# A change to a kernel

A Trainium2 kernel in Tile. Each change is traced through the code before it is run; then its result is given, and at the end why.

## The inputs

From the reference program:

~~~python
D_MODEL = 2048
BATCH = 1
SEQ = 256
DEPTH = 2
HEAD_DIM = 64
SGU_WIDTH = D_MODEL // 2
N_SGU_HEADS = SGU_WIDTH // HEAD_DIM
SGU_HEAD_DIM = SGU_WIDTH // N_SGU_HEADS
CHUNK = 128
ATTN_WIDTH = D_MODEL - SGU_WIDTH
N_Q_HEADS = ATTN_WIDTH // HEAD_DIM
N_KV_HEADS = 4
GROUP = N_Q_HEADS // N_KV_HEADS
WINDOW = 128
BLOCK = 128
NUM_BUCKETS = 32
MAX_DISTANCE = 128
IN_WIDTH = 2 * SGU_WIDTH + N_Q_HEADS * HEAD_DIM + 2 * N_KV_HEADS * HEAD_DIM
D_FF = -(-8 * D_MODEL // (3 * 256)) * 256
EPS = 1e-6
NEG_INF = -1e30
kernel_name = "hybrid_sgu_swa_sink_trunk"
_drawn_inputs = setup_inputs
def setup_inputs(seed: int = 0) -> dict:
    key = jax.random.key(seed)
    ks = jax.random.split(key, 20)
    f32 = jnp.float32
    nrm = lambda k, shape, sc: jax.random.normal(k, shape, f32) * sc
    gain = lambda k, shape: 1.0 + 0.02 * jax.random.normal(k, shape, f32)
    return {
        "x": jax.random.normal(ks[0], (BATCH, SEQ, D_MODEL), f32),
        "rel_bias": nrm(ks[1], (NUM_BUCKETS, N_Q_HEADS), 0.1),
        "norm1_g": gain(ks[2], (DEPTH, D_MODEL)),
        "w_in": nrm(ks[3], (DEPTH, D_MODEL, IN_WIDTH), D_MODEL ** -0.5),
        "sgu_norm_g": gain(ks[4], (DEPTH, N_SGU_HEADS, SGU_HEAD_DIM)),
        "sgu_w": nrm(ks[5], (DEPTH, N_SGU_HEADS, CHUNK, CHUNK), CHUNK ** -0.5),
        "sgu_b": gain(ks[6], (DEPTH, N_SGU_HEADS, CHUNK)),
        "q_norm_g": gain(ks[7], (DEPTH, HEAD_DIM)),
        "k_norm_g": gain(ks[8], (DEPTH, HEAD_DIM)),
        "sinks": nrm(ks[9], (DEPTH, N_Q_HEADS), 0.5),
        "out_norm_a": gain(ks[10], (DEPTH, SGU_WIDTH)),
        "out_norm_b": gain(ks[11], (DEPTH, ATTN_WIDTH)),
        "w_out": nrm(ks[12], (DEPTH, D_MODEL, D_MODEL), D_MODEL ** -0.5),
        "norm2_g": gain(ks[13], (DEPTH, D_MODEL)),
        "w_gate": nrm(ks[14], (DEPTH, D_MODEL, D_FF), D_MODEL ** -0.5),
        "w_up": nrm(ks[15], (DEPTH, D_MODEL, D_FF), D_MODEL ** -0.5),
        "w_down": nrm(ks[16], (DEPTH, D_FF, D_MODEL), D_FF ** -0.5),
    }
def setup_inputs(seed=0):
    import zlib
    import numpy as np
    out = dict(_drawn_inputs(seed))
    spreads = {}
    factors = {'sgu_norm_g': 7.437,
     'sgu_b': 4.959,
     'q_norm_g': 4.72,
     'k_norm_g': 4.646,
     'out_norm_a': 3.962,
     'out_norm_b': 3.755,
     'norm2_g': 3.852,
     'sinks': 5.55}
    for name, (base, spread) in spreads.items():
        noise = np.random.default_rng([zlib.crc32(name.encode()), seed]).standard_normal(out[name].shape)
        drawn = base * np.exp(spread * noise) if base else spread * noise
        out[name] = __import__('jax').numpy.asarray(drawn.astype(out[name].dtype))
    for name, factor in factors.items():
        out[name] = (out[name] * factor).astype(out[name].dtype)
    return out
~~~

## The kernel

This version passes the check below.

~~~python
import itertools
import math
from contextlib import ExitStack
import numpy as np
import concourse.bass as bass
import concourse.tile as tile
from concourse import mybir
from concourse.masks import make_identity
from concourse._compat import with_exitstack
F32 = mybir.dt.float32
F32R = mybir.dt.float32r
BF16 = mybir.dt.bfloat16
AF = mybir.ActivationFunctionType
ALU = mybir.AluOpType
AX = mybir.AxisListType
PSUM = bass.MemoryType.PSUM
P = 128
D = 2048
SEQ = 256
NTOK = SEQ // P
L = 2
HD = 64
NH = 16
NKV = 4
GRP = NH // NKV
WIN = 128
NBUCKET = 32
MAXDIST = 128
SW = 1024
DFF = 5632
NB = 512
KT = D // P
EPS = 1e-6
NEG = -1e30
NI = 3584 // NB
NFF = DFF // NB
ND = D // NB
S_BLOCKS = (1, 2, 3, 4, 5, 6, 7, 8, 9, 10)
GU_BLOCKS = tuple(b for b in range(NFF) if b not in S_BLOCKS)
CHUNK = (2, 3)
ACT_TILES = 8
HALVES = 30 * len(S_BLOCKS)
STD_UNITS = 8 * NFF + 16 * len(GU_BLOCKS)
TAIL = 16
WARM = 12
UNIT_AT = ((8, 11, 14, 17, 20, 24), (8, 11, 14, 17, 21, 25))
KV_NORM = (31, 0)
KV_T = (8, 6)
V_NORM = ((12, 2), (0, 0))
U_GATED = ((1, 1), (1, 1))
Q_PACE = (1.5, 1)
GAP = (4.5, 2.5)
Q_STEPS = 30
Q_FROM = 8
Q_UNITS = (20, 24)
Q1_AT = 6
Q_T = (((4, 6), (6, 9)), ((4, 6), (4, 7)))
SPATIAL_AT = (((8, 10), (9, 11)), ((6, 9), (7, 10)))
U_AT = (((5, 8), (2, 4)), ((3, 7), (2, 3)))
END_AT = (((22, 26), (30, 32)), ((22, 27), (31, 33)))
S_OUT = (False, True)
EXT_A_WAIT = 0.5
FF_FIRST = 5
EXT_AT = (6.5, 8, 11, 13, 16, 18, 21.5, 24)
MASK_AFTER = ((5, 5), (4, 4))
GATE_LOAD = ((24, 29), (5, 15))
PARTS = (
    "a0 a0 a1 a1 a0 a0 a1 a1 a2 a2 a2 a2 a3 a3 a3 a3 b0 b0 b1 b1 b0 b0 b1 b1 b2 b2 b2 b2 b3 b3 b3 b3",
    "a0 a0 s a0 s a0 a1 s a1 s a1 s a1 s b0 s b0 s b0 s b0 s b1 s b1 s b1 s b1 s b2 b2 b2 b2 b3 b3 b3 b3",
)
C_G1 = 0
C_G2 = C_G1 + KT
C_GA = C_G2 + KT
C_GB = C_GA + KT // 2
C_SB = C_GB + KT // 2
C_SK = C_SB + NH
C_QG = C_SK + NH
C_KG = C_QG + 1
C_L = C_KG + 1
@with_exitstack
def trunk(ctx, tc, x, xt, w_in, w_q, w_out, w_oa, w_gate, w_up, w_down, sgu_w, sgu_g, consts,
          band, out):
    nc = tc.nc
    cp = ctx.enter_context(tc.tile_pool(name="cp", bufs=1))
    wp = ctx.enter_context(tc.tile_pool(name="wp", bufs=1))
    tp = ctx.enter_context(tc.tile_pool(name="tp", bufs=8))
    zp = ctx.enter_context(tc.tile_pool(name="zp", bufs=8))
    ap = ctx.enter_context(tc.tile_pool(name="ap", bufs=2))
    sp = ctx.enter_context(tc.tile_pool(name="sp", bufs=4))
    pa = ctx.enter_context(tc.tile_pool(name="pa", bufs=5, space=PSUM))
    pd = ctx.enter_context(tc.tile_pool(name="pd", bufs=2, space=PSUM))
    pm = ctx.enter_context(tc.tile_pool(name="pm", bufs=1, space=PSUM))
    def f(t):
        return t.bitcast(F32)
    def raw_load(src, parts=1):
        raw = wp.tile([P, 2, NB], F32, tag="raw", name="raw", bufs=8)
        n = 2 // parts
        for i in range(parts):
            nc.sync.dma_start(raw[:, i * n : (i + 1) * n, :], src[:, i * n : (i + 1) * n, :])
        return raw
    def split2(raw):
        wh = wp.tile([P, 2, NB], F32R, tag="wh", name="wh", bufs=5)
        wl = wp.tile([P, 2, NB], F32R, tag="wl", name="wl", bufs=4)
        step = 2 if clock[0] > 1 else 1
        for j in range(0, 2, step):
            src = raw[:, j : j + step, :]
            nc.scalar.copy(wh[:, j : j + step, :], src)
            nc.vector.tensor_tensor(
                wl[:, j : j + step, :], src, f(wh[:, j : j + step, :]), ALU.subtract
            )
        return wh, wl
    clock = [0]
    serial = itertools.count()
    pending = []
    def later(delay, fn):
        pending.append((clock[0] + delay, next(serial), fn))
    def tick(w=1.0):
        clock[0] += w
        due = sorted((e for e in pending if e[0] <= clock[0]), key=lambda e: e[:2])
        pending[:] = [e for e in pending if e[0] > clock[0]]
        for e in due:
            e[2]()
    def new_acc(pool=pa, tag="acc"):
        return [pool.tile([P, NB], F32, tag=tag, name=f"{tag}{t}") for t in range(NTOK)]
    turns = itertools.count()
    solo = [False]
    few = [False]
    def small_ps(shape, name):
        if solo[0]:
            return pm.tile(shape, F32, tag="sm", name=name)
        homes = ((pm, "sm"), (pd, "dacc"), (pd, "dacc"), (pa, "acc"))
        pool, tag = homes[next(turns) % (3 if few[0] else 4)]
        return pool.tile(shape, F32, tag=tag, name=name)
    def mm3(acc, ah, al, wh, wl, first, last, again=False):
        nc.tensor.matmul(acc, ah, wh, start=first, stop=False, skip_group_check=again)
        nc.tensor.matmul(acc, ah, wl, start=False, stop=False, skip_group_check=again)
        nc.tensor.matmul(acc, al, wh, start=False, stop=last, skip_group_check=again)
    def unit(src, acts, acc, first, last, again=False):
        raw = raw_load(src, 2 if clock[0] < 4 else 1)
        wh, wl = split2(raw)
        for j in range(2):
            act, aj = acts[j]
            for t in range(NTOK):
                ts = slice(t * P, (t + 1) * P)
                mm3(
                    acc[t], act[:, 0, aj, ts], act[:, 1, aj, ts], wh[:, j, :], wl[:, j, :],
                    first and j == 0, last and j == 1, again,
                )
        tick()
    def product(srcs, pairs, *pool):
        acc = new_acc(*pool)
        n = len(srcs)
        for i, src in enumerate(srcs):
            unit(src, [(pairs[i], 0), (pairs[i], 1)], acc, i == 0, i == n - 1)
            yield
        return acc
    def run(steps, each=lambda: None):
        while True:
            try:
                next(steps)
            except StopIteration as e:
                return e.value
            each()
    cst = cp.tile([P, L, C_L], F32, tag="cst", name="cst")
    nc.sync.dma_start(cst, consts)
    junk = zp.tile([P, NB], BF16, tag="z", name="junk")
    nc.vector.memset(junk, 1.0)
    heat = small_ps([P, NB], "heat")
    for i in range(WARM):
        nc.tensor.matmul(heat, junk[:, :P], junk, start=i == 0, stop=i == WARM - 1)
    mhalf = cp.tile([P, 16], F32, tag="mhalf", name="mhalf")
    nc.vector.memset(mhalf, -0.5)
    tab = cp.tile([P, 16], F32, tag="tab", name="tab")
    nc.scalar.activation(tab, mhalf, AF.Gelu)
    ident = cp.tile([P, P], F32, tag="ident", name="ident")
    make_identity(nc, ident)
    def small(shape, name):
        return sp.tile(shape, F32, tag=name, name=name)
    anchor = [None]
    def inv_rms(ss, n, width):
        ms = small([P, n], f"ms{n}")
        nc.vector.tensor_scalar(ms, ss, 1.0 / width, EPS, ALU.mult, ALU.add)
        r = small([P, n], f"ir{n}")
        anchor[0] = nc.gpsimd.tensor_tensor(r, ms, mhalf[:, :n], ALU.pow)
        return r
    def split_gain(ps, lay, col, tag):
        pair = tp.tile([P, 2, 2, SEQ], F32R, tag=tag, name=tag)
        for j in range(2):
            g = cst[:, lay, col + j : col + j + 1]
            nc.scalar.activation(pair[:, 0, j, :], ps[:, j, :], AF.Copy, scale=g)
            nc.vector.scalar_tensor_tensor(
                pair[:, 1, j, :], ps[:, j, :], g, f(pair[:, 0, j, :]), ALU.mult, ALU.subtract
            )
        return pair
    def transpose_pair(blocks, ps=None):
        ps = small_ps([P, 2, SEQ], "ps_t") if ps is None else ps
        for j in range(2):
            for t in range(NTOK):
                nc.tensor.transpose(
                    ps[:, j, t * P : (t + 1) * P], blocks[t][:, j * P : (j + 1) * P], ident
                )
        return ps
    def sum_sq(dst, src):
        void = zp.tile([P, NB], BF16, tag="z", name="void")
        nc.scalar.activation(void[:, : src.free_size()], src, AF.Square, accum_out=dst)
    def finish_rms(ss, width):
        tot = small([P, NTOK], "tot")
        nc.vector.tensor_reduce(tot, ss, AX.X, ALU.add)
        r = inv_rms(tot, NTOK, width)
        return [r[:, t : t + 1] for t in range(NTOK)]
    def head_inv(zs, n, then, gap=1.5):
        sqs = []
        for z in zs:
            sq = zp.tile([P, NB], F32, tag="z", name="sq")
            nc.scalar.activation(sq[:, : n * HD], z, AF.Square)
            sqs.append(sq)
        def power():
            ss = small([P, NTOK * n], f"hs{n}")
            for t, sq in enumerate(sqs):
                nc.vector.tensor_reduce(
                    ss[:, t * n : (t + 1) * n],
                    sq[:, : n * HD].rearrange("p (h d) -> p h d", d=HD), AX.X, ALU.add,
                )
            r = inv_rms(ss, NTOK * n, HD)
            later(gap, lambda: then([r[:, t * n : (t + 1) * n] for t in range(NTOK)]))
        later(1, power)
    def bc(a, n):
        return a.unsqueeze(2).to_broadcast([P, a.shape[1], n])
    xres = cp.tile([P, NTOK, D], F32, tag="xres", name="xres")
    pairs1 = []
    ss1 = small([P, NTOK, ND], "ss4")
    def gained(ps, lay, col):
        g = zp.tile([P, 2, SEQ], F32, tag="z", name="g")
        for j in range(2):
            nc.scalar.activation(
                g[:, j, :], ps[:, j, :], AF.Copy, scale=cst[:, lay, col + j : col + j + 1]
            )
        return g
    def extend(g, pool, tag, ext, wait=1, e=None):
        q = g.rearrange("p j (t c) -> p (j t) c", t=NTOK)
        e = zp.tile([P, 4, P], F32, tag="z", name="e") if e is None else e
        nc.vector.tensor_tensor(
            e[:, 0:2, :], q[:, 0::3, :], q[:, 1:2, :].to_broadcast([P, 2, P]), ALU.subtract
        )
        nc.vector.scalar_tensor_tensor(
            e[:, 2, :], e[:, 0, :], -1.0, q[:, 3, :], ALU.mult, ALU.subtract
        )
        nc.vector.scalar_tensor_tensor(
            e[:, 3, :], e[:, 2, :], -1.0, q[:, 2, :], ALU.mult, ALU.subtract
        )
        def split():
            x = pool.tile([P, 2, 4, P], F32R, tag=tag, name="ext", bufs=8)
            nc.scalar.copy(x[:, 0], e)
            nc.vector.tensor_tensor(x[:, 1], e, f(x[:, 0]), ALU.subtract)
            ext.append(x)
        later(wait, split)
    def combine(ps, lay, col, ext):
        g = gained(ps, lay, col)
        pair = tp.tile([P, 2, 2, SEQ], F32R, tag="hT", name="hT")
        nc.scalar.copy(pair[:, 0], g)
        nc.vector.tensor_tensor(pair[:, 1], g, f(pair[:, 0]), ALU.subtract)
        extend(g, ap, "big", ext)
        return pair
    def combine_a(ps, lay, col, ext):
        ge = tp.tile([P, 2, NB], F32, tag="hT", name="ge")
        g = ge[:, 0].rearrange("p (j c) -> p j c", j=2)
        for j in range(2):
            nc.scalar.activation(
                g[:, j, :], ps[:, j, :], AF.Copy, scale=cst[:, lay, col + j : col + j + 1]
            )
        pair = tp.tile([P, 2, 2, SEQ], F32R, tag="aT", name="aT")
        nc.scalar.copy(pair[:, 0], g)
        nc.vector.tensor_tensor(pair[:, 1], g, f(pair[:, 0]), ALU.subtract)
        extend(g, tp, "hT", ext, EXT_A_WAIT, ge[:, 1].rearrange("p (n c) -> p n c", n=4))
        return pair
    def seven(src, pairs, ext, out, end=lambda sg: None, soon=False, by_dma=(), put_off=False):
        bank = [pa.tile([P, NB], F32, tag="acc", name=f"m{i}") for i in range(5)]
        def s_unit(raw, m, i, op, first, last):
            wh, wl = split2(raw)
            for j in range(2):
                ah, al = (op(2 * i + j, h) for h in range(2))
                mm3(
                    bank[m], ah, al, wh[:, j, :], wl[:, j, :], first and j == 0,
                    last and j == 1, m in (0, 2),
                )
            tick(0.5)
        def a_op(k, t):
            return lambda p, h: pairs[p][:, h, k, t * P : (t + 1) * P]
        def e_op(n):
            return lambda p, h: ext[p][:, h, n, :]
        kept = []
        before = []
        for i in range(4):
            b11 = raw_load(src(0, 0, i))
            b12 = raw_load(src(0, 1, i))
            b22 = raw_load(src(1, 1, i))
            t2 = ap.tile([P, 2, NB], F32, tag="spt", name="t2", bufs=4)
            first, last = i == 0, i == 3
            s_unit(b11, 0, i, a_op(0, 0), first, last)
            yield
            if soon and first:
                s_unit(b22, 4, i, e_op(3), first, last)
                yield
            nc.vector.tensor_tensor(b11, b11, b12, ALU.add)
            nc.vector.tensor_tensor(t2, b11, b22, ALU.add)
            if i in by_dma:
                nc.gpsimd.dma_start(b12, src(1, 1, i), accum_op=ALU.add)
            s_unit(b11, 1, i, e_op(1), first, last)
            yield
            if i not in by_dma:
                nc.vector.tensor_tensor(b12, b12, b22, ALU.add)
            s_unit(t2, 3, i, e_op(2), first, last)
            anchor[0] = nc.gpsimd.dma_start(t2, src(1, 0, i), accum_op=ALU.add)
            yield
            if before:
                s_unit(*before.pop())
                yield
            if not (soon and first):
                s_unit(b22, 4, i, e_op(3), first, last)
                yield
            kept.append(t2)
            if put_off and i in by_dma and not last:
                before.append((b12, 2, i, e_op(0), first, last))
                continue
            s_unit(b12, 2, i, e_op(0), first, last)
            yield
        m0, c12, c21, c22 = (
            zp.tile([P, NB], F32, tag="z", name=v) for v in ("m0", "c12", "c21", "c22")
        )
        nc.scalar.copy(m0, bank[0])
        nc.vector.tensor_tensor(m0, bank[3], m0, ALU.add)
        yield
        def add(out, x, y):
            nc.vector.tensor_tensor(out, x, y, ALU.add)
        steps = {
            0: lambda: add(c21, bank[2], m0),
            1: lambda: (nc.scalar.copy(bank[2], c21), add(c12, bank[1], m0)),
            2: lambda: (add(c22, bank[1], c21), add(c12, bank[4], c12)),
            5: lambda: out(0, bank[0], m0, c12),
        }
        for i in range(8):
            if i < 4:
                s_unit(raw_load(src(1, 0, i)), 0, i, a_op(1, 0), False, i == 3)
            else:
                s_unit(kept[i - 4], 2, i - 4, a_op(1, 1), False, i == 7)
            yield
            steps.get(i, lambda: None)()
        later(1, lambda: out(1, bank[2], c21, c22))
        end([m0, c21])
        yield
    def seven_low(src, pairs, ext, out):
        def half(raw, acc, op, i, first=False, stop=False):
            wh, wl = split2(raw)
            for j in range(2):
                ah, al = (op(2 * i + j, h) for h in range(2))
                mm3(
                    acc, ah, al, wh[:, j, :], wl[:, j, :], first and i + j == 0,
                    stop and i + j == 2, not first,
                )
            tick(0.5)
        def a_op(k, t):
            return lambda p, h: pairs[p][:, h, k, t * P : (t + 1) * P]
        def e_op(n):
            return lambda p, h: ext[p][:, h, n, :]
        def bank(name):
            return pa.tile([P, NB], F32, tag="acc", name=name)
        def held(name):
            return tp.tile([P, 2, NB], F32, tag="hT", name=name)
        x, y, s = [], [], []
        acc0 = bank("l0")
        for i in range(2):
            x.append(raw_load(src(0, 0, i)))
            y.append(held("ys"))
            nc.sync.dma_start(y[i], src(0, 1, i))
            b22 = raw_load(src(1, 1, i))
            s.append(held("ss"))
            half(x[i], acc0, a_op(0, 0), i, True, True)
            yield
            nc.vector.tensor_tensor(x[i], x[i], y[i], ALU.add)
            nc.vector.tensor_tensor(s[i], x[i], b22, ALU.add)
            anchor[0] = nc.gpsimd.dma_start(y[i], src(1, 1, i), accum_op=ALU.add)
        acc1 = bank("l1")
        nc.scalar.copy(acc1, acc0)
        for i in range(2):
            half(s[i], acc1, e_op(2), i, False, True)
            anchor[0] = nc.gpsimd.dma_start(s[i], src(1, 0, i), accum_op=ALU.add)
            yield
        mp = wp.tile([P, 2, NB], F32, tag="raw", name="mp", bufs=8)
        nc.scalar.copy(mp[:, 0], acc1)
        acc2 = bank("l2")
        for i in range(2):
            half(y[i], acc2, e_op(0), i, True, True)
            yield
        nc.scalar.copy(mp[:, 1], acc2)
        for i in range(2):
            half(raw_load(src(1, 0, i)), acc0, a_op(1, 0), i, False, True)
            yield
        out(0, 0, acc0, 1)
        for i in range(2):
            half(x[i], acc1, e_op(1), i, False, True)
            yield
        nc.vector.tensor_tensor(mp[:, 1], acc1, mp[:, 1], ALU.add)
        for i in range(2):
            half(s[i], acc2, a_op(1, 1), i, False, True)
            yield
            if i == 0:
                out(1, 1, mp[:, 1], -1)
        nc.vector.tensor_tensor(mp[:, 0], acc2, mp[:, 0], ALU.add)
        for i in range(2):
            half(raw_load(src(1, 1, i)), acc1, e_op(3), i, False, True)
            yield
            if i == 0:
                out(0, 1, mp[:, 0], 1)
        out(1, 0, acc1, -1)
    def q_product(lay, pairs, ext):
        q = {"k": 0}
        q["steps"] = seven(
            lambda r, c, i: w_q[lay, c, i, r], pairs, ext, lambda *a: q["out"](*a),
            soon=True, by_dma=range(4 if lay == 0 else 0),
        )
        return q
    def q_to(q, share):
        while q["k"] < min(share, 1) * Q_STEPS:
            solo[0] = True
            next(q["steps"])
            q["k"] += 1
            solo[0] = q["k"] < Q_STEPS
    ext1 = []
    xrs = [None]
    def first_pair(p, pairs=pairs1, ext=ext1):
        if p % 2 == 0:
            xrs[0] = ap.tile([P, 4, SEQ], F32, tag="big", name="xr", bufs=8)
        xr = xrs[0][:, 2 * (p % 2) : 2 * (p % 2) + 2, :]
        nc.sync.dma_start(xr, xt[:, 2 * p : 2 * p + 2, :])
        pairs.append(split_gain(xr, 0, C_G1 + 2 * p, "hT"))
        at = EXT_AT[p] - clock[0]
        later(at, lambda: extend(gained(xr, 0, C_G1 + 2 * p), tp, "aT", ext, 2))
    def load_x(t, h, ss=ss1):
        c = slice(h * D // 2, (h + 1) * D // 2)
        nc.sync.dma_start(xres[:, t, c], x[t * P : (t + 1) * P, c])
        for n in range(2 * h, 2 * h + 2):
            sum_sq(ss[:, t, n : n + 1], xres[:, t, n * NB : (n + 1) * NB])
    for p in range(2):
        first_pair(p)
    for p in range(2, KT // 2):
        later(p - 1, lambda p=p: first_pair(p))
    for i in range(2 * NTOK):
        later(7 + 2.5 * i, lambda i=i: load_x(i // 2, i % 2))
    now_q = q_product(0, pairs1, ext1)
    for lay in range(L):
        layer = {}
        def begin(lay=lay, layer=layer, ss1=ss1):
            layer["rstd1"] = finish_rms(ss1, D)
            nsink = small([P, NH], "nsink")
            nc.vector.tensor_scalar(nsink, cst[:, lay, C_SK : C_SK + NH], -1.0, None, ALU.mult)
            layer["nsink"] = nsink
            nr = small([P, NTOK], "nr")
            layer["nrstd1"] = [nr[:, t : t + 1] for t in range(NTOK)]
            def negate():
                for t in range(NTOK):
                    nc.vector.tensor_scalar(
                        layer["nrstd1"][t], layer["rstd1"][t], -1.0, None, ALU.mult
                    )
            later(4, negate)
        zkv = []
        kT = zp.tile([P, 2, SEQ], F32, tag="z", name="kT")
        def kv_norm(acc, lay=lay, layer=layer, zkv=zkv, kT=kT):
            kd = []
            zz = ap.tile([P, NTOK, NB], F32, tag="big", name="zkv", bufs=8)
            for t in range(NTOK):
                zkv.append(zz[:, t])
                if lay > 0:
                    nc.scalar.activation(zz[:, t], acc[t], AF.Copy, scale=layer["rstd1"][t])
                else:
                    nc.scalar.copy(zz[:, t], acc[t])
            def scaled(inv):
                for t in range(NTOK):
                    k = zp.tile([P, NKV, HD], F32, tag="z", name="k")
                    kin = zkv[t][:, : NKV * HD].rearrange("p (h d) -> p h d", d=HD)
                    nc.vector.tensor_tensor(k, kin, bc(inv[t], HD), ALU.mult)
                    kd.append(k.rearrange("p h d -> p (h d)"))
            def to_T():
                ps = transpose_pair(kd)
                nc.scalar.activation(kT, ps, AF.Copy, scale=cst[:, lay, C_KG : C_KG + 1])
            def norm():
                if lay == 0:
                    for t in range(NTOK):
                        nc.scalar.mul(zkv[t], zkv[t], layer["rstd1"][t])
                head_inv([z[:, : NKV * HD] for z in zkv], NKV, scaled, GAP[lay])
                later(KV_T[lay], to_T)
            later(KV_NORM[lay], norm)
        qT = [
            ap.tile([P, 4, SEQ], F32, tag="big", name=f"qT{b}", bufs=8) for b in range(2)
        ]
        qz = ([], [])
        def q_out(t, psum, z, c, layer=layer, qz=qz):
            nc.scalar.activation(z, psum, AF.Copy, scale=layer["rstd1"][t])
            qz[0].append(z)
            qz[1].append(c)
        def q_norm(b, lay=lay, layer=layer, qT=qT, qz=qz):
            qn = qz[b]
            if b == 1:
                for t in range(NTOK):
                    nc.scalar.mul(qn[t], qn[t], layer["nrstd1"][t])
            def scaled(inv):
                for t in range(NTOK):
                    z3 = qn[t].rearrange("p (h d) -> p h d", d=HD)
                    nc.vector.tensor_tensor(z3, z3, bc(inv[t], HD), ALU.mult)
            head_inv(qn, 8, scaled)
            def to_T(c):
                ps = transpose_pair([qn[t][:, 2 * c * P : (2 * c + 2) * P] for t in range(NTOK)])
                nc.scalar.activation(
                    qT[b][:, 2 * c : 2 * c + 2, :], ps, AF.Copy,
                    scale=cst[:, lay, C_QG : C_QG + 1],
                )
            for c in range(2):
                later(Q_T[lay][b][c], lambda c=c: to_T(c))
        ssb = small([P, NTOK, 2], "ssb")
        ob = {}
        bias = {}
        pairs_b = [None] * NKV
        def load_bias(g, bias=bias):
            bt = ap.tile([P, GRP, SEQ], F32, tag="big", name="bias", bufs=8)
            nc.gpsimd.dma_start(bt, band[g])
            bias[g] = bt
        def attend(gp, t, i0, n, zkv=zkv, kT=kT, qT=qT, ob=ob, bias=bias, layer=layer):
            nk = (t + 1) * P
            nh = 2 * n
            isl = slice(i0, i0 + n)
            nsink = layer["nsink"].rearrange("p (g i) -> p g i", i=GRP)[:, 2 * gp : 2 * gp + 2, isl]
            s = ap.tile([P, 2, n, nk], F32, tag="spt", name="s", bufs=4)
            ps = [small_ps([P, n, nk], f"ps_s{r}") for r in range(2)]
            for i in range(n):
                for r in range(2):
                    rows = slice(HD * r, HD * r + HD)
                    nc.tensor.matmul(
                        ps[r][:, i, :], qT[gp][rows, i0 + i, t * P : (t + 1) * P], kT[rows, gp, :nk],
                        start=True, stop=True,
                    )
            for r in range(2):
                nc.vector.scalar_tensor_tensor(
                    s[:, r], ps[r], 1.0 / math.sqrt(HD), bias[2 * gp + r][:, isl, SEQ - nk :],
                    ALU.mult, ALU.add,
                )
            def row(name):
                return small([P, 2 * GRP], name)[:, :nh].rearrange("p (r i) -> p r i", r=2)
            m, nm, es, den, rden = (row(v) for v in ("m", "nm", "es", "den", "rden"))
            nc.vector.tensor_reduce(m, s, AX.X, ALU.max)
            nc.vector.scalar_tensor_tensor(nm, m, -1.0, nsink, ALU.mult, ALU.min)
            nc.vector.tensor_tensor(es, nm, nsink, ALU.subtract)
            def exps():
                for r in range(2):
                    for i in range(n):
                        nc.scalar.activation(
                            s[:, r, i], s[:, r, i], AF.Exp, bias=nm[:, r, i : i + 1],
                            accum_out=den[:, r, i : i + 1],
                        )
                nc.scalar.activation(es, es, AF.Exp)
            s8 = s.rearrange("p r i (b k) -> p (r i b) k", k=P)
            pts = []
            def turn():
                pt = ap.tile([P, 8, P], F32, tag="spt", name="pt", bufs=4)
                pts.append(pt)
                for half in range(2):
                    pst = small_ps([P, 4, P], "ps_p")
                    for i in range(4):
                        nc.tensor.transpose(pst[:, i, :], s8[:, 4 * half + i, :], ident)
                    nc.scalar.copy(pt[:, 4 * half : 4 * half + 4], pst)
            def weigh():
                pt = pts[0]
                nc.vector.tensor_tensor(rden, den, es, ALU.add)
                nc.vector.reciprocal(rden, rden)
                pv = small_ps([P, 2, n, HD], "ps_v")
                for r in range(2):
                    cols = slice((NKV + 2 * gp + r) * HD, (NKV + 2 * gp + r + 1) * HD)
                    for i in range(n):
                        for b in range(t + 1):
                            nc.tensor.matmul(
                                pv[:, r, i], pt[:, (r * n + i) * (t + 1) + b, :], zkv[b][:, cols],
                                start=b == 0, stop=b == t,
                            )
                if (gp, t) not in ob:
                    ob[gp, t] = zp.tile([P, NB], F32, tag="z", name="ob")
                o4 = ob[gp, t].rearrange("p (r i d) -> p r i d", r=2, d=HD)[:, :, isl]
                nc.vector.tensor_tensor(
                    o4, pv, rden.unsqueeze(3).to_broadcast([P, 2, n, HD]), ALU.mult
                )
            later(1, exps)
            later(2.95, turn)
            later(5, weigh)
        def attend_end(gp, r, lay=lay, ob=ob, ssb=ssb, pairs_b=pairs_b):
            if r == 0:
                for t in range(NTOK):
                    sum_sq(ssb[:, t, gp : gp + 1], ob[gp, t])
            g = 2 * gp + r
            ps = transpose_pair([ob[gp, t][:, r * 2 * P : (r + 1) * 2 * P] for t in range(NTOK)])
            pairs_b[g] = split_gain(ps, lay, C_GB + 2 * g, "aT")
        gate = {}
        wms = {}
        def gate_load(b, lay=lay, wms=wms):
            wm = ap.tile([P, 8, P], F32, tag="big", name="wm", bufs=8)
            with tc.issue_after(anchor[0].ins):
                nc.gpsimd.dma_start(wm, sgu_w[lay, :, 8 * b : 8 * b + 8, :])
            wms[b] = wm
            def mask():
                with tc.issue_after(anchor[0].ins):
                    nc.gpsimd.affine_select(
                        out=wm, in_=wm, pattern=[[0, 8], [1, P]], compare_op=ALU.is_ge, fill=0.0,
                        base=0, channel_multiplier=-1,
                    )
            later(MASK_AFTER[lay][b], mask)
        def v_gate(b, acc, lay=lay, layer=layer, gate=gate, wms=wms):
            gb = zp.tile([P, NB], F32, tag="z", name="gb")
            nc.scalar.dma_start(gb, sgu_g[lay, b * NB : (b + 1) * NB].partition_broadcast(P))
            v = ap.tile([P, NTOK, NB], F32, tag="big", name="v", bufs=8)
            vh = v.rearrange("p c (h d) -> p h c d", d=HD)
            gate[b] = v
            def spatial(half):
                hs = slice(4 * half, 4 * half + 4)
                ps = small_ps([P, 4, NTOK, HD], "ps_g")
                for h in range(4):
                    nc.tensor.matmul(
                        ps[:, h], wms[b][:, 4 * half + h, :], vh[:, 4 * half + h],
                        start=True, stop=True,
                    )
                sb = cst[:, lay, C_SB + 8 * b + 4 * half : C_SB + 8 * b + 4 * half + 4]
                for t in range(NTOK):
                    nc.vector.tensor_tensor(vh[:, hs, t], ps[:, :, t], bc(sb, HD), ALU.add)
            for t in range(NTOK):
                nc.scalar.activation(v[:, t], acc[t], AF.Gelu, scale=layer["rstd1"][t])
            def scaled(inv):
                for t in range(NTOK):
                    v3 = v[:, t].rearrange("p (h d) -> p h d", d=HD)
                    nc.vector.tensor_tensor(v3, v3, bc(inv[t], HD), ALU.mult)
                    nc.vector.tensor_tensor(v[:, t], v[:, t], gb, ALU.mult)
            def norm():
                head_inv([v[:, t] for t in range(NTOK)], 8, scaled, GAP[lay])
                for half in range(2):
                    later(SPATIAL_AT[lay][b][half], lambda half=half: spatial(half))
            if V_NORM[lay][b]:
                later(V_NORM[lay][b], norm)
            else:
                norm()
        ssa = small([P, NTOK, 2], "ssa")
        pairs_a = []
        ext_a = []
        def u_gated(b, acc, lay=lay, layer=layer, gate=gate, ssa=ssa, pairs_a=pairs_a, ext_a=ext_a):
            us = []
            for t in range(NTOK):
                u = zp.tile([P, NB], F32, tag="z", name="u")
                nc.scalar.activation(u, acc[t], AF.Gelu, scale=layer["rstd1"][t])
                us.append(u)
            def gated():
                for t, u in enumerate(us):
                    nc.vector.tensor_tensor(u, u, gate[b][:, t], ALU.mult)
            def squares():
                for t, u in enumerate(us):
                    sum_sq(ssa[:, t, b : b + 1], u)
            later(U_GATED[lay][b], gated)
            later(U_GATED[lay][b] + 1, squares)
            def to_T(c):
                ps = transpose_pair([us[t][:, 2 * c * P : (2 * c + 2) * P] for t in range(NTOK)])
                if S_OUT[lay]:
                    pairs_a.append(combine_a(ps, lay, C_GA + 4 * b + 2 * c, ext_a))
                else:
                    pairs_a.append(split_gain(ps, lay, C_GA + 4 * b + 2 * c, "aT"))
            for c in range(2):
                later(U_AT[lay][b][c], lambda c=c: to_T(c))
        def norm_block(n, ss, pairs, lay, col, ext=None):
            def to_T(c):
                lo = n * NB + 2 * c * P
                ps = pm.tile([P, 2, SEQ], F32, tag="sm", name="ps_n")
                transpose_pair([xres[:, t, lo : lo + 2 * P] for t in range(NTOK)], ps)
                at = col + 4 * n + 2 * c
                pairs.append(
                    split_gain(ps, lay, at, "hT") if ext is None else combine(ps, lay, at, ext)
                )
            for c in range(2):
                later(2 + c, lambda c=c: to_T(c))
            for t in range(NTOK):
                sum_sq(ss[:, t, n : n + 1], xres[:, t, n * NB : (n + 1) * NB])
        def block(nb, *pool, lay=lay, pairs=pairs1):
            return product([w_in[lay, nb, c] for c in range(KT // 2)], pairs, *pool)
        now_q["out"] = q_out
        count = [ND * 2 if lay > 0 else -Q_FROM]
        def with_q(q=now_q, count=count, lay=lay):
            count[0] += 1
            if count[0] > 0:
                q_to(q, (count[0] / Q_UNITS[lay]) ** Q_PACE[lay])
        later(1 if lay > 0 else 18, begin)
        beside = (pd, "dacc")
        kv_norm(run(block(4, *(beside if lay > 0 else ())), with_q))
        later(GATE_LOAD[lay][0], lambda gate_load=gate_load: gate_load(0))
        later(GATE_LOAD[lay][1], lambda gate_load=gate_load: gate_load(1))
        v_gate(0, run(block(2, *beside), with_q))
        if lay == 0:
            v_gate(1, run(block(3, *beside), with_q))
        if lay == 0:
            acc_u = product([w_in[lay, 0, c] for c in range(KT // 2)], pairs1, *beside)
            for _ in range(Q_UNITS[0] - 16):
                next(acc_u)
                with_q()
        later(1, lambda q_norm=q_norm: q_norm(0))
        later(Q1_AT, lambda q_norm=q_norm: q_norm(1))
        for g in range(2):
            load_bias(g)
        units = [(gp, t, i0, n) for gp in range(2) for t, i0, n in ((0, 0, GRP), (1, 0, 2), (1, 2, 2))]
        for i, (gp, t, i0, n) in enumerate(units):
            at = UNIT_AT[lay][i]
            later(at, lambda gp=gp, t=t, i0=i0, n=n, attend=attend: attend(gp, t, i0, n))
            if i == 2:
                for g in range(2, NKV):
                    later(at, lambda g=g, load_bias=load_bias: load_bias(g))
        for gp in range(2):
            for r in range(2):
                later(END_AT[lay][gp][r], lambda gp=gp, r=r, attend_end=attend_end: attend_end(gp, r))
        rstds = {}
        def finish_mixed(kind, ss, lay=lay, rstds=rstds):
            rstds[kind] = finish_rms(ss, SW)
            if kind == "a" and S_OUT[lay]:
                na = small([P, NTOK], "na")
                def negate():
                    for t in range(NTOK):
                        nc.vector.tensor_scalar(
                            na[:, t : t + 1], rstds["a"][t], -1.0, None, ALU.mult
                        )
                later(3, negate)
                rstds["na"] = [na[:, t : t + 1] for t in range(NTOK)]
        later(END_AT[lay][1][0] + 1, lambda ssb=ssb, finish_mixed=finish_mixed: finish_mixed("b", ssb))
        if lay > 0:
            v_gate(1, run(block(3)))
        for b in range(2):
            u_gated(b, run(acc_u if lay == 0 and b == 0 else block(b)))
        later(3, lambda ssa=ssa, finish_mixed=finish_mixed: finish_mixed("a", ssa))
        ss2 = small([P, NTOK, ND], "ss4")
        pairs2 = []
        ext2 = []
        def part(kind, n, rstds=rstds):
            pairs, base = (pairs_b, NKV) if kind == "b" else (pairs_a, 0)
            acc = new_acc()
            for c in range(NKV):
                unit(w_out[lay, n, base + c], [(pairs[c], 0), (pairs[c], 1)], acc, c == 0, c == NKV - 1)
                yield
            for t in range(NTOK):
                xs = xres[:, t, n * NB : (n + 1) * NB]
                nc.vector.scalar_tensor_tensor(
                    xs, acc[t], rstds[kind][t], xs, ALU.mult, ALU.add
                )
        def residual(n, t, c, sign, rstds=rstds):
            xs = xres[:, t, n * NB : (n + 1) * NB]
            r = rstds["a"][t] if sign > 0 else rstds["na"][t]
            nc.vector.scalar_tensor_tensor(xs, c, r, xs, ALU.mult, ALU.add)
        parts = {}
        whole = {}
        def complete(n, whole=whole, ss2=ss2, pairs2=pairs2, ext2=ext2, norm_block=norm_block):
            whole[n] = whole.get(n, 0) + 1
            if whole[n] == 2:
                norm_block(n, ss2, pairs2, lay, C_G2, ext2)
        low = seven_low(
            lambda r, c, i: w_oa[lay, c, i, r], pairs_a, ext_a,
            lambda c, t, acc, sign: residual(2 + c, t, acc, sign),
        )
        n_low = 0
        for name in PARTS[lay].split():
            if name == "s":
                few[0] = True
                next(low)
                n_low += 1
                continue
            kind, n = name[0], int(name[1])
            if name not in parts:
                parts[name] = [part(kind, n), 0]
            if n_low == 14:
                next(low, None)
                few[0] = False
                n_low += 1
                for m in range(2, ND):
                    complete(m)
            next(parts[name][0])
            parts[name][1] += 1
            if parts[name][1] == NKV:
                next(parts[name][0], None)
                complete(n)
        rstd2 = finish_rms(ss2, D)
        nr = small([P, NTOK], "nr")
        nrstd2 = [nr[:, t : t + 1] for t in range(NTOK)]
        def negate(rstd2=rstd2, nrstd2=nrstd2):
            for t in range(NTOK):
                nc.vector.tensor_scalar(nrstd2[t], rstd2[t], -1.0, None, ALU.mult)
        later(2, negate)
        ss1 = small([P, NTOK, ND], "ss4")
        pairs1 = []
        ext1 = []
        final_out = lay == L - 1
        pairs_f = {}
        def act_T(b, c, sg, pairs_f=pairs_f):
            ps = pm.tile([P, 2, SEQ], F32, tag="sm", name="ps_f")
            transpose_pair([sg[t][:, 2 * c * P : (2 * c + 2) * P] for t in range(NTOK)], ps)
            pair = tp.tile([P, 2, 2, SEQ], F32R, tag="aT", name="aT")
            nc.scalar.copy(pair[:, 0], ps)
            nc.vector.tensor_tensor(pair[:, 1], ps, f(pair[:, 0]), ALU.subtract)
            pairs_f.setdefault(b, []).append(pair)
        held = []
        live = [0]
        def release(live=live, held=held, act_T=act_T):
            while held and live[0] < ACT_TILES:
                live[0] += 1
                act_T(*held.pop(0))
        def act_later(b, sg, held=held, release=release):
            for c in range(2):
                def ready(c=c):
                    held.append((b, c, sg))
                    release()
                later(2 + c, ready)
        def gated(t, psum, sg, c, rstd2=rstd2, nrstd2=nrstd2):
            nc.scalar.activation(sg, psum, AF.Silu, scale=rstd2[t])
            nc.vector.scalar_tensor_tensor(sg, c, nrstd2[t], sg, ALU.mult, ALU.mult)
        def s_block(b, lay=lay, pairs2=pairs2, ext2=ext2, gated=gated, act_later=act_later):
            return seven(
                lambda r, c, i: (w_gate, w_up)[c][lay, b, i, r], pairs2, ext2, gated,
                lambda sg: act_later(b, sg), soon=b == S_BLOCKS[0], by_dma=(0, 2), put_off=True,
            )
        seven_done = [False]
        def s_stream(s_block=s_block):
            for b in S_BLOCKS:
                yield from s_block(b)
        seeds = []
        left = [NFF]
        def even(b, w, lay=lay, pairs2=pairs2):
            acc = new_acc(pd, "dacc")
            for i in range(4):
                for q in range(2):
                    acts = [(pairs2[2 * i + j], q) for j in range(2)]
                    unit(w[lay, b, i, q], acts, acc, i == 0 and q == 0, i == 3 and q == 1)
                    yield True
            return acc
        def gate_up(b, even=even, act_later=act_later, seeds=seeds, left=left):
            acc = yield from even(b, w_gate)
            sg = []
            for t in range(NTOK):
                s = zp.tile([P, NB], F32, tag="z", name="sg")
                nc.scalar.activation(s, acc[t], AF.Silu, scale=rstd2[t])
                sg.append(s)
            acc = yield from even(b, w_up)
            for t in range(NTOK):
                nc.vector.scalar_tensor_tensor(
                    sg[t], acc[t], rstd2[t], sg[t], ALU.mult, ALU.mult
                )
                later(1.5 + 0.5 * t, lambda t=t: left[0] < NFF or seeds[0](0, t))
            act_later(b, sg)
        accs = {}
        full = {}
        def seed(n, t, accs=accs, final_out=final_out, seven_done=seven_done):
            if (n, t) not in accs:
                on_pa = seven_done[0] and (final_out or n == 1)
                pool, tag = (pa, "acc") if on_pa else (pd, "dacc")
                accs[n, t] = pool.tile([P, NB], F32, tag=tag, name=f"{tag}{t}")
                nc.scalar.copy(accs[n, t], xres[:, t, n * NB : (n + 1) * NB])
        seeds.append(seed)
        def flush(t, full=full):
            if t in full:
                full.pop(t)()
        def turn_over(t, token, nxt, full=full, flush=flush, seed=seed):
            if full.get(t) is token:
                flush(t)
                if nxt is not None:
                    seed(nxt, t)
        def down(blocks, lay=lay, pairs_f=pairs_f, norm_block=norm_block, ss1=ss1, pairs1=pairs1, ext1=ext1, left=left, live=live, release=release, accs=accs, full=full, seed=seed, flush=flush, turn_over=turn_over):
            left[0] -= len(blocks)
            final = left[0] == 0
            last = final and lay == L - 1
            def out_of(n, t, acc):
                parts = 2 if last and n == ND - 1 and t == NTOK - 1 else 1
                w = NB // parts
                for i in range(parts):
                    cs = slice(n * NB + i * w, n * NB + (i + 1) * w)
                    xs = xres[:, t, cs]
                    by_vector = i == 1 and t == 1
                    (nc.vector.tensor_copy if by_vector else nc.scalar.copy)(
                        xs, acc[:, i * w : (i + 1) * w]
                    )
                    if last:
                        queue = nc.scalar if parts > 1 and t == 1 and i == 0 else nc.sync
                        queue.dma_start(out[t * P : (t + 1) * P, cs], xs)
                if t == NTOK - 1 and final and lay < L - 1:
                    norm_block(n, ss1, pairs1, lay + 1, C_G1, ext1)
            for n in range(ND):
                for t in range(NTOK):
                    if seven_done[0] and (last or n == 1):
                        seed(n, t)
                        flush(t)
                    else:
                        flush(t)
                        seed(n, t)
                if seven_done[0] and n < (ND - 1 if last else 2):
                    for t in range(NTOK):
                        seed(n + 1, t)
                acc = [accs.pop((n, t)) for t in range(NTOK)]
                for k, b in enumerate(blocks):
                    for c in range(2):
                        pair = pairs_f[b][c]
                        unit(
                            w_down[lay, b, n, c], [(pair, 0), (pair, 1)], acc,
                            False, k == len(blocks) - 1 and c == 1, True,
                        )
                        if n == ND - 1:
                            live[0] -= 1
                            release()
                        yield True
                end = final and n == ND - 1
                for t in range(NTOK):
                    token = lambda n=n, t=t, acc=acc: out_of(n, t, acc[t])
                    full[t] = token
                    if end:
                        flush(t)
                    else:
                        nxt = (n + 1) % ND
                        later(1 + 0.5 * t, lambda t=t, token=token, nxt=nxt: turn_over(t, token, nxt))
        def std_stream(gate_up=gate_up, down=down, pairs_f=pairs_f, left=left):
            gus = list(GU_BLOCKS)
            downed = set()
            while left[0]:
                full = [b for b in sorted(pairs_f) if len(pairs_f[b]) == 2 and b not in downed]
                rest = left[0] == len(full)
                if len(full) >= (CHUNK[0] if downed else 1) or rest:
                    blocks = full[: CHUNK[1]]
                    downed.update(blocks)
                    yield from down(blocks)
                elif gus:
                    yield from gate_up(gus.pop(0))
                else:
                    yield False
        other = std_stream()
        done = 0
        while done < FF_FIRST and next(other):
            done += 1
        for k, _ in enumerate(s_stream()):
            while done < FF_FIRST + (k + 1) * (STD_UNITS - TAIL - FF_FIRST) / HALVES and next(other, False):
                done += 1
        seven_done[0] = True
        if lay < L - 1:
            now_q = q_product(lay + 1, pairs1, ext1)
        done = -2 * ND
        for went in other:
            if not went:
                tick()
                continue
            done += 1
            if lay < L - 1 and done > 0:
                q_to(now_q, done / Q_UNITS[1])
def _bucket(dist):
    n = np.maximum(dist, 0)
    exact = NBUCKET // 2
    nf = np.maximum(n, 1).astype(np.float32)
    large = exact + (
        np.log(nf / np.float32(exact)) / np.float32(math.log(MAXDIST / exact))
        * np.float32(NBUCKET - exact)
    ).astype(np.int32)
    return np.where(n < exact, n, np.minimum(large, NBUCKET - 1))
def _blocks(w):
    l, k, n = w.shape
    return np.ascontiguousarray(
        w.reshape(l, k // (2 * P), 2, P, n // NB, NB).transpose(0, 4, 1, 3, 2, 5)
    )
def _parities(w):
    l, k, n = w.shape
    return w.reshape(l, k // (4 * P), 2, 2, P, n // NB, NB).transpose(0, 5, 1, 3, 4, 2, 6)
def _cols(g):
    return g.reshape(-1, P).T
def kernel(**inputs):
    import concourse.bacc as bacc
    from concourse.bass_utils import run_bass_kernel_spmd
    a = {k: np.asarray(v) for k, v in inputs.items()}
    x = a["x"].reshape(SEQ, D)
    xt = x.T.reshape(KT, P, SEQ).transpose(1, 0, 2)
    consts = np.concatenate(
        [
            np.concatenate(
                [
                    _cols(a["norm1_g"][l]),
                    _cols(a["norm2_g"][l]),
                    _cols(a["out_norm_a"][l]),
                    _cols(a["out_norm_b"][l]),
                    a["sgu_b"][l].T,
                    np.broadcast_to(a["sinks"][l], (P, NH)),
                    np.concatenate([a["q_norm_g"][l]] * 2)[:, None],
                    np.concatenate([a["k_norm_g"][l]] * 2)[:, None],
                ],
                axis=1,
            )[:, None]
            for l in range(L)
        ],
        axis=1,
    )
    dist = np.arange(P)[:, None] + P - np.arange(SEQ)[None]
    valid = (dist >= 0) & (dist < WIN)
    band = np.where(valid[..., None], a["rel_bias"][_bucket(dist)], np.float32(NEG))
    band = band.transpose(2, 0, 1).reshape(NKV, GRP, P, SEQ).transpose(0, 2, 1, 3)
    q0, q1 = 2 * SW, 2 * SW + NH * HD
    wq = a["w_in"][:, :, q0:q1].reshape(L, D, 2, 2, GRP, HD).transpose(0, 1, 2, 4, 3, 5)
    w_in = np.concatenate([a["w_in"][:, :, :q0], a["w_in"][:, :, q1:]], axis=2)
    down = a["w_down"].reshape(L, NFF, 2, 2, P, ND, NB).transpose(0, 1, 5, 2, 4, 3, 6)
    arrays = {
        "x": x,
        "xt": xt,
        "w_in": _blocks(w_in),
        "w_q": _parities(wq.reshape(L, D, NH * HD)),
        "w_out": _blocks(a["w_out"]),
        "w_oa": _parities(a["w_out"][:, :SW, 2 * NB :]),
        "w_gate": _parities(a["w_gate"]),
        "w_up": _parities(a["w_up"]),
        "w_down": down,
        "sgu_w": a["sgu_w"].transpose(0, 3, 1, 2),
        "sgu_g": a["sgu_norm_g"].reshape(L, SW),
        "consts": consts,
        "band": band,
    }
    arrays = {f"in_{k}_dram": np.ascontiguousarray(v) for k, v in arrays.items()}
    nc = bacc.Bacc("TRN2", target_bir_lowering=False, num_devices=1, dynamic_dma_scratch_size=4096)
    args = [
        nc.dram_tensor(k, v.shape, mybir.dt.from_np(v.dtype), kind="ExternalInput").ap()
        for k, v in arrays.items()
    ]
    args.append(nc.dram_tensor("out_0_dram", (SEQ, D), F32, kind="ExternalOutput").ap())
    with tile.TileContext(nc) as tc:
        trunk(tc, *args)
    r = run_bass_kernel_spmd(nc, [arrays], core_ids=[0])
    return r.results[0]["out_0_dram"].reshape(1, SEQ, D)
~~~

## The check

Each version is built for the chip and then run in the instruction-level simulator with its race detector on. The run must end, and the outputs must be finite and agree with the reference within bounds. A version can fail by a data race, a semaphore race, a deadlock, NaN or inf, wrong values, a read of memory that it has not written, or a refusal by the build. The simulator fills memory that was never written with NaN and refuses most reads of bytes that still belong to an earlier tile. Tile gives a tile its slot at its first write; tiles of one tag take their slots in the order in which the code first writes them, while other ready work may be reordered; a deadlock over slots is found when the kernel is built.

## Change 1, to the kernel above

~~~diff
--- before.py
+++ after.py
@@ -43,7 +43,7 @@
 STD_UNITS = 8 * NFF + 16 * len(GU_BLOCKS)
 TAIL = 16
 WARM = 12
-UNIT_AT = ((8, 11, 14, 17, 20, 24), (8, 11, 14, 17, 21, 25))
+UNIT_AT = ((7.5, 10, 12.5, 15.5, 18, 20.5), (8, 11, 14, 17, 21, 25))
 KV_NORM = (31, 0)
 KV_T = (8, 6)
 V_NORM = ((12, 2), (0, 0))
@@ -57,15 +57,15 @@
 Q_T = (((4, 6), (6, 9)), ((4, 6), (4, 7)))
 SPATIAL_AT = (((8, 10), (9, 11)), ((6, 9), (7, 10)))
 U_AT = (((5, 8), (2, 4)), ((3, 7), (2, 3)))
-END_AT = (((22, 26), (30, 32)), ((22, 27), (31, 33)))
-S_OUT = (False, True)
+END_AT = (((21, 24), (26.5, 28.5)), ((22, 27), (31, 33)))
+S_OUT = (True, True)
 EXT_A_WAIT = 0.5
 FF_FIRST = 5
 EXT_AT = (6.5, 8, 11, 13, 16, 18, 21.5, 24)
 MASK_AFTER = ((5, 5), (4, 4))
 GATE_LOAD = ((24, 29), (5, 15))
 PARTS = (
-    "a0 a0 a1 a1 a0 a0 a1 a1 a2 a2 a2 a2 a3 a3 a3 a3 b0 b0 b1 b1 b0 b0 b1 b1 b2 b2 b2 b2 b3 b3 b3 b3",
+    "a0 a0 s a0 a1 s a0 a1 s s a1 s s a1 s s b0 s b0 s b0 s b0 s s s b1 b1 b1 b1 b2 b2 b2 b2 b3 b3 b3 b3",
     "a0 a0 s a0 s a0 a1 s a1 s a1 s a1 s b0 s b0 s b0 s b0 s b1 s b1 s b1 s b1 s b2 b2 b2 b2 b3 b3 b3 b3",
 )
 C_G1 = 0
~~~

### Trace

**1. Hunks.**
- `UNIT_AT[0]` moves the six layer-0 `attend` calls earlier. It touches tag "spt" (4 slots), "z" (8), the small row tags (4) and the bias loads in "big".
- `END_AT[0]` moves `attend_end` and `finish_mixed("b")`, so also `pairs_b` in "aT".
- `S_OUT[0]=True` makes layer 0 use `combine_a`, with `ge` and `ext` in "hT", and adds the tile "na".
- `PARTS[0]` drops a2/a3, adds "s" steps (`seven_low`: `l0`, `l1`, `l2` in "acc", `ys`/`ss` in "hT", `mp` in "raw") and interleaves a0 with a1 in another order.

**2. Counts in `PARTS[0]`.** The "s" entries are 1+1+2+2+2, then 1+1+1+3 = 14. `seven_low` has seven loops of two yields, 14. The first b1 meets `if n_low == 14`, runs `next(low, None)` to emit the last `out(1, 0, acc1, -1)`, then `complete(2)` and `complete(3)`. a0, a1, b0..b3 appear four times each. `w_oa` holds both layers and columns from `2 * NB`, so `2 + c` is the right block.

**3. Clock.** Let c be the clock where the layer-0 attends are registered; `acc_u` has four units left. `u_gated(0)` is at c+4, `u_gated(1)` at c+12. The parts then tick: 13, 14, s 14.5, 15.5, 16.5, s 17, 18, 19, s 19.5, s 20, 21, s 21.5, s 22, 23, s 23.5, s 24, b0 25, s 25.5, b0 26.5, s 27, b0 28, s 28.5, b0 29.5, s 30, 30.5, 31.

**4. Is `pairs_a` there for each index?** `U_AT[0]` gives transposes at 9, 12, 14, 16 (fires 16.5). a0's third unit starts at 14.5 with pair 2; its fourth at 17 with pair 3. s#1 needs pairs 0,1; s#2 starts at 16.5 and needs 2,3. The last `ext` is split at 17, and `e_op(2)` first reads at 19. All exist.

**5. Are the scales there?** `squares` for b=1 runs at 14, `finish_mixed("a")` is due at 15 and fires at 15.5, and a0 finishes at 18. `negate` for `na` is due at 18.5; the first sign -1 output comes after s#11. Closed.

**6. Attention times.** The attends fire at 8, 10, 13, 15.5, 18, 21. The gp=1 attend at 15.5 needs both halves of `qT[1]`: `q_norm(1)` at 6 plus (6, 9) gives 12 and 15, and `sorted` runs 15 before 15.5. The last `weigh` is due 26.0 and fires in the 26.5 tick before `attend_end(1,0)` at 26.5. b0's third unit begins at 27 with `pairs_b[2]`; its fourth begins at 28.5, where `pairs_b[3]` has just been made. `finish_mixed("b")` fires at 28, before b0's residual at 29.5. The margin is zero ticks but the order holds.

**7. Can "hT" deadlock?** `pairs1` fills all eight slots until block(1). The first `ge` at c+9 follows the emission of units 0..4, the last readers of five pairs, so slots come free. By 12 all eight are spent. Later first writes: ext0..2, ge3, ys0, then ss0, ys1, ext3: eight live. `ge3` is released by the ext3 split, and `ss1` takes that slot. `pairs2` starts only after 31.5, when `seven_low` has ended. No cycle.

**8. PSUM "acc", five banks.** a0 two, l0 one, a1 two: five. a0's residual is emitted at 18, before `nc.scalar.copy(acc1, acc0)` at s#3; l1 and, at s#5, l2 take its banks. a1 ends at 23, b0 takes its two. b1 follows b0's residual. `few[0] = True` keeps `small_ps` off this tag from s#1 on; earlier ones are read at once by instructions needing only older matmuls. The PSUM page's rule that `first_mm` clears a whole bank × quadrant is met: each bank carries one group, and continuations pass `not first`, with `start` false, onto bits set by an earlier matmul. But l1 is seeded by ScalarE, and its first matmul has no `first_mm`.

**9. That seed.** By the PSUM page an add onto an engine-written value needs the bit set. The bank must have been written by a matmul over all 512 columns since its last `first_mm`. The slot l1 takes is one of a0's just-freed banks (all five others are live), and a0's chain wrote all 512 columns. The bits are set, so it adds.

**10. "spt", "z", "big".** At tick 13, s1, s2, pt0, pt1 make four; `weigh0` follows. At 21, s4, s5, pt3 and then pt4, with `weigh3` before it. "z" peaks at kT, two q, two u, two ob and a void: eight. Bias 2 and 3 at 13 join zkv, two qT, two biases and v1: eight.

**11. Weighing.** No fault was found. The riskiest access is l1's accumulation onto a ScalarE seed, closed by a0's full-width matmuls in the bank it inherits; next is `pairs_b[3]` at 28.5, closed by `tick` running due calls before the next unit. A pass is forecast, with leftover doubt over slot order.

Verdict before the run: it passes the check (chance of passing: 82 in 100).

### Result

The version passed the check.

## Why change 1 passed

A near version read memory that it had not written, or went out of bounds:

~~~text
RuntimeError: Attempt to read data for sbuf tensor qT1_125 (id: 18) accessed memory that's potentially conflicting with
  - wm_943 (line 601, id: 191)
~~~

From that version to this one:

~~~diff
--- before.py
+++ after.py
@@ -44,5 +44,5 @@
 TAIL = 16
 WARM = 12
-UNIT_AT = ((7.5, 10, 12.5, 15, 18, 20.5), (8, 11, 14, 17, 21, 25))
+UNIT_AT = ((7.5, 10, 12.5, 15.5, 18, 20.5), (8, 11, 14, 17, 21, 25))
 KV_NORM = (31, 0)
 KV_T = (8, 6)
~~~

The tightest place is the first `attend` with `gp=1`. `Q1_AT = 6` fires `q_norm(1)` at clock c+6. `Q_T[0][1] = (6, 9)` then queues the two `to_T` calls that fill `qT[1]` for c+12 and c+15. That `attend` is the fourth entry of `units`, with i0=0 and n=4, so it reads all four column blocks of `qT[1]`.

At 15.5 both calls come due in the tick from 14.5 to 15.5, and `tick` sorts by due time, so the last `to_T` is emitted first.

In the near version the entry is 15. Both are then due at c+15, and `key=lambda e: e[:2]` breaks the tie by serial. The attend was registered at c and `to_T` at c+6, so the attend goes first and reads blocks 2 and 3 before any write. Those bytes were an earlier tile's: the message names `qT1` against `wm`, both of tag "big". It does not name the instructions; the only entry that the diff moves is this attend's, and only attends with `gp=1` read `qT[1]`.

The kernel before the change had 17 there, two ticks after the write. The deciding rule comes from the code: equal due times run in registration order, and Tile can track only a write already emitted.

The trace in hindsight. Step 6 decided it: `qT[1]` halves at 12 and 15, and "`sorted` runs 15 before 15.5". It did not examine a tie, and step 11 ranked two other accesses as riskier.

Step 9, "all five others are live", is false. The tag has five banks in all; when `l1` takes one, only l0 and a1's two are live. The conclusion survives, since both free banks were a0's.

Step 7, "ext0..2, ge3, ys0", is wrong as an order of later writes. ext0 is split at 10; ys0 is written in s#1 from 14, before ext2 (14.5) and ge3 (16.5). The count of eight live still holds.

Step 10's peak for "z" is false as listed. The two q tiles are last read by the `to_T` due at 15, which runs before the `weigh` that first writes the second `ob`, so two q and two `ob` are never live together.

The pass settles the slot-order doubt for the simulator; a chip was not run.

To carry over. When a delay in a deferred-call schedule is moved, compute the absolute due time of the last writer of every tile the call reads, and treat an equal due time as an order set by registration, which can put the reader first.
